# Two-layer trunk with convolution/S5 mixing, forget-gated attention, spatial gating and feed-forward

A Trainium2 kernel in Tile, and a series of changes to it. Each change is traced through the code, then its result is given.

The kernel carries 512 prompt and 32 decode tokens through two layers, with the columns cut into the two `HALVES` of 256 and 288. `phase` streams weight units: `prefetch` loads each by DMA and splits it into `wh` and `wl`, the products go to a PSUM tile, and with `lag=1` a consumer such as `c_in` drains each entry one step after it is issued. Each step calls `each(m_)` first and advances queued generators through `run`, first in first out, while `need` runs them until a tag is discarded. In `mixer_odd` the gate rows `FQ` and `FK`, which lie inside `uT`, are copied by `split_heads` into `QA` and `KA` for the attention pipeline. Reads and writes of tiles are ordered by dependencies tracked in program order, and tiles of one tag share that tag's slots.

## The inputs

The reference program's inputs, by name, type and shape:

~~~text
x_prompt: float32 [1, 512, 1024]
x_sample: float32 [1, 32, 1024]
p_prompt: float32 [2, 1, 512, 256]
p_sample: float32 [2, 1, 32, 256]
cache_conv_a: float32 [1, 1, 2, 512]
state_ssm_re: float32 [1, 1, 32, 64]
state_ssm_im: float32 [1, 1, 32, 64]
cache_k: float32 [1, 1, 256, 8, 64]
cache_v: float32 [1, 1, 256, 8, 64]
cache_logf: float32 [1, 1, 256, 8]
cache_ffn_conv: float32 [2, 1, 2, 5632]
g_mix_pre: float32 [2, 1024]
g_mix_post: float32 [2, 1024]
g_ffn_pre: float32 [2, 1024]
g_ffn_post: float32 [2, 1024]
w_even_in: float32 [1, 1024, 2048]
w_conv_a: float32 [1, 3, 512]
s5_a_re: float32 [1, 32, 64]
s5_a_im: float32 [1, 32, 64]
s5_log_dt: float32 [1, 32]
s5_b_re: float32 [1, 32, 64, 16]
s5_b_im: float32 [1, 32, 64, 16]
s5_c_re: float32 [1, 32, 16, 64]
s5_c_im: float32 [1, 32, 16, 64]
s5_d: float32 [1, 32, 16]
w_glu: float32 [1, 512, 512]
w_even_out: float32 [1, 1024, 1024]
w_odd_in: float32 [1, 1024, 2568]
b_forget: float32 [1, 8]
w_spatial: float32 [1, 8, 128, 128]
b_spatial: float32 [1, 8, 128]
g_gmlp_v: float32 [1, 512]
w_odd_out: float32 [1, 1024, 1024]
w_ffn_up: float32 [2, 1024, 5632]
w_ffn_conv: float32 [2, 3, 5632]
w_ffn_down: float32 [2, 2816, 1024]
w_ple: float32 [2, 256, 1024]
w_ple_gate: float32 [2, 1024, 1024]
~~~

## The kernel

This version passes the check below. Parts that the changes do not touch are left out, as marked.

~~~python
from contextlib import ExitStack
import numpy as np
import concourse.bass as bass
import concourse.tile as tile
from concourse import mybir
from concourse._compat import with_exitstack
F32 = mybir.dt.float32
F32R = mybir.dt.float32r
I32 = mybir.dt.int32
AF = mybir.ActivationFunctionType
OP = mybir.AluOpType
PSUM = bass.MemoryType.PSUM
D = 1024
SEQ = 512
DEC = 32
T = SEQ + DEC
S0 = SEQ
HALVES = ((0, 256), (256, T - 256))
NUP = 44
NG = 22
FF_PARTS = ((0, 8), (8, 16), (16, 22))
M = 137
SS0 = 129
MAGIC = 12582912.0
LOG2E = 1.4426950408889634
EPS = 1e-6
NEG = -1e30
PC = {}
def _pc(name, n):
    PC[name] = (PC["_n"], n)
    PC["_n"] += n
PC["_n"] = 0
for _n, _w in (("g_mix_pre", 16), ("g_mix_post", 16), ("g_ffn_pre", 16), ("g_ffn_post", 16),
               ("conv_a", 12), ("hist_a", 8), ("a_re", 16), ("a_im", 16),
               ("log_dt", 16), ("st_re", 16), ("st_im", 16), ("d", 16), ("b_forget", 1),
               ("g_gmlp", 4), ("conv_f", 264)):
    _pc(_n, _w)
NPRM = PC["_n"]
NPRM0 = PC["conv_f"][0]
NCST = 128 + 128 + 32
def units():
# ... lines 42 to 44 left out
    for layer in range(2):
# ... lines 46 to 49 left out
        u += [("w_ple%d" % layer, i, 8) for i in range(2)]
        u += [("w_gate%d" % layer, i, 8) for i in range(8)]
        if layer == 0:
            u += [("w_odd_in", i, 8) for i in range(20)]
            u += [("w_odd_out", i, 8) for i in range(8)]
    return u
@with_exitstack
def trunk_kernel(ctx: ExitStack, tc: tile.TileContext, A: dict):
    nc = tc.nc
    vec, act, pool_e, pe = nc.vector, nc.scalar, nc.gpsimd, nc.tensor
    const = ctx.enter_context(tc.tile_pool(name="const", bufs=1))
    main = ctx.enter_context(tc.tile_pool(name="main", bufs=1))
    small = ctx.enter_context(tc.tile_pool(name="small", bufs=2))
    mm = ctx.enter_context(tc.tile_pool(name="mm", bufs=3, space=PSUM))
    ulist = units()
    loaded = []
    wmain = ctx.enter_context(tc.tile_pool(name="wmain", bufs=4))
    wsc = {"extra": None, "base": 0, "end": 0, "ring": 4}
    def wscope(n, extra=None):
        wsc.update(extra=extra, base=wsc["end"], end=wsc["end"] + n, ring=4 if extra is None else 8)
    def prefetch(i):
        while len(loaded) <= min(i, wsc["end"] + 3, len(ulist) - 1):
            n, ex = len(loaded) - wsc["base"], wsc["extra"]
            if len(loaded) >= wsc["end"] or n < 4:
                ex = None
            wp = ex if ex is not None and n // 4 % 2 else wmain
            rp, rb = (ex, 1) if ex is not None and n % 3 == 2 else (wmain, 2)
            name, idx, K = ulist[len(loaded)]
            raw = rp.tile([128, 8, 128], F32, tag="raw", name="raw", bufs=rb)
            wh = wp.tile([128, 8, 128], F32R, tag="wh", name="wh", bufs=4)
            wl = wp.tile([128, 8, 128], F32R, tag="wl", name="wl", bufs=4)
            for k in range(0, K, 4) if not loaded else (0,):
                k = slice(k, k + 4 if not loaded else K)
                nc.sync.dma_start(raw[:, k], A[name][idx][:, k])
                act.activation(wh[:, k], raw[:, k], AF.Copy)
                vec.tensor_tensor(wl[:, k], raw[:, k], wh[:, k], op=OP.subtract)
            loaded.append((wh, wl))
    psc = {"extra": None, "st": None, "n": 0, "of": (7, 2)}
    def ps_tile():
        psc["n"] += 1
        p_ = psc["extra"] if psc["extra"] is not None and psc["n"] % psc["of"][0] % psc["of"][1] == 0 else mm
        return p_.tile([128, 512], F32, tag="mm", name="ps")
    ucur = [0]
    def take(n):
        i = ucur[0]
        ucur[0] += n
        return list(range(i, i + n))
# ... lines 97 to 105 left out
    waiting = set()
    def task(gen, *tags):
        waiting.update(tags)
        tasks.append(gen)
    def run(n=1):
        while n > 0 and tasks:
            try:
                n = 0 if next(tasks[0]) else n - 1
            except StopIteration:
                tasks.pop(0)
    def need(*tags):
        while any(t in waiting for t in tags):
            run()
    def finish():
        while tasks:
            run()
    def now(gen):
        try:
            while True:
                next(gen)
        except StopIteration as e:
            return e.value
    def phase(n, K, src, consume, delta=4, after=(None, None), each=None, rate=2, lag=1):
        us = take(n)
        seq = []
        for i in range(n + delta):
            if i < n:
                seq.append((0, i))
            if i >= delta:
                seq.append((1, i - delta))
        pend = []
        def drain():
            half, i, ps = pend.pop(0)
            need(("r", half))
            consume(half, i, ps[:, :HALVES[half][1]])
            if i == n - 1 and after[half] is not None:
                after[half]()
        for m_, (half, i) in enumerate(seq):
            if each is not None:
                each(m_)
            prefetch(us[i])
            need(("x", half))
            c0, w = HALVES[half]
            ps = ps_tile()
            xh, xl, off = src(half)
            mm_job(ps, us[i], range(K), xh, xl, off, w)
            if half == 1:
                prefetch(us[i] + wsc["ring"])
            elif m_ < delta:
                prefetch(us[0] + wsc["ring"] - 1)
            pend.append((half, i, ps))
            run(rate)
            while len(pend) > lag:
                drain()
        while pend:
            drain()
    prm = const.tile([128, NPRM], F32, tag="prm", name="prm")
    nc.sync.dma_start(prm[:, 0:NPRM0], A["prm"][:, 0:NPRM0])
    cst = const.tile([128, NCST], F32, tag="cst", name="cst")
# ... lines 165 to 167 left out
    ones = const.tile([128, 1], F32, tag="ones", name="ones")
    vec.memset(ones, 1.0)
    mhalf = const.tile([128, 4], F32, tag="mhalf", name="mhalf")
    zero = const.tile([128, 8], F32, tag="zero", name="zero")
    vec.memset(zero, 0.0)
    warm = mm.tile([128, 512], F32, tag="mm", name="warm")
# ... lines 174 to 178 left out
    def P(name, j=0, n=1):
        o, _ = PC[name]
        return prm[:, o + j:o + j + n]
    hca = const.tile([128, NUP, 2], F32, tag="hca", name="hca")
    hcs = const.tile([128, 2, NUP, 2], F32, tag="hcs", name="hcs")
    fout = const.tile([128, 2, NUP, 4], F32, tag="fout", name="fout")
    Xh = main.tile([128, 8, T], F32R, tag="xh", name="Xh")
    Xl = main.tile([128, 8, T], F32R, tag="xl", name="Xl")
    def new_h():
        return main.tile([128, 8, T], F32, tag="h", name="h")
    def src_x(half):
        return Xh, Xl, HALVES[half][0]
    UW = 9 * 34
    def block_view(U, half):
        if half == 0:
            return [U[:, j:j + 256] for j in range(3)]
        U3 = U[:, 0:UW].rearrange("p (b c) -> p b c", c=34)
        return [U3[:, :, j:j + 32] for j in range(3)]
    def like(t, half):
        return t if half == 0 else t.rearrange("p (b c) -> p b c", c=32)
    def on_pool(o, a):
        pool_e.tensor_copy(o, a)
    def on_act(o, a):
        act.activation(o, a, AF.Copy)
# ... lines 203 to 210 left out
    def ends(U, o, copy=on_pool):
        copy(o, U[:, 0:UW].rearrange("p (b c) -> p b c", c=34)[:, 7:9, 32:34])
    def taps(U, half, t, w):
        v, t = block_view(U, half), like(t, half)
        act.activation(t, v[2], AF.Copy, scale=w(2))
        vec.scalar_tensor_tensor(t, v[1], w(1), t, op0=OP.mult, op1=OP.add)
        vec.scalar_tensor_tensor(t, v[0], w(0), t, op0=OP.mult, op1=OP.add)
    class Stat:
        def __init__(self, half):
            self.half, self.ss = half, None
        def add(self, src, scale=None):
            w = HALVES[self.half][1]
            first = self.ss is None
            t = small.tile([128, T - 256], F32, tag="ss%d" % self.half if first else "sq", name="sq",
                           bufs=1 if first else 3)
            act.activation(t[:, :w], src, AF.Square)
            if first:
                self.ss = t
            else:
                vec.tensor_tensor(self.ss[:, :w], self.ss[:, :w], t[:, :w], op=OP.add)
        def fin(self, nfeat, out=None, ps=None):
# ... lines 232 to 234 left out
            rp = (psc["st"] or mm).tile([128, 512], F32, tag="mm", name="rp") if ps is None else ps
# ... lines 236 to 238 left out
            mc = small.tile([128, 4], F32, tag="mc", name="mc")
            vec.tensor_scalar(mc[:, :nb], pc[:, :nb], 1.0 / nfeat, EPS, op0=OP.mult, op1=OP.add)
            rc = small.tile([128, 4], F32, tag="rc", name="rc")
# ... lines 242 to 245 left out
            rB = out if out is not None else small.tile([128, T - 256], F32, tag="rB%d" % self.half,
# ... lines 247 to 249 left out
    def split_x(k, c0, n, src, g=None):
        xh_, xl_ = Xh[:, k, c0:c0 + n], Xl[:, k, c0:c0 + n]
        act.activation(xh_, src, AF.Copy, scale=1.0 if g is None else g)
        if g is None:
            vec.tensor_tensor(xl_, src, xh_, op=OP.subtract)
        else:
            vec.scalar_tensor_tensor(xl_, src, g, xh_, op0=OP.mult, op1=OP.subtract)
    def residual(half, h, y, st, gpost, gnext, rB=None):
        c0, w = HALVES[half]
        yield True
# ... lines 260 to 275 left out
        waiting.discard(("r", half))
    def out_proj(layer, h, y, rB):
        st = [Stat(0), Stat(1)]
        def c_out(half, j, ps):
            act.activation(y[half][:, j], ps, AF.Copy)
            st[half].add(y[half][:, j])
        def a_out(half):
            def f():
                task(residual(half, h, y[half], st[half], ("g_mix_post", layer),
                              ("g_ffn_pre", layer), rB), ("x", half), ("r", half))
            return f
        phase(8, 8, src_x, c_out, delta=6, after=(a_out(0), a_out(1)), rate=4)
    def tail(layer, h, next_g):
        fs = ExitStack()
        ff = fs.enter_context(tc.tile_pool(name="ff%d" % layer, bufs=2))
        wscope(8 + 2 * NG + 24 + 11, fs.enter_context(tc.tile_pool(name="wf%d" % layer, bufs=4)))
        psc["extra"] = fs.enter_context(tc.tile_pool(name="fp%d" % layer, bufs=4, space=PSUM))
        psc["of"] = (7, 2)
        psc["st"] = fs.enter_context(tc.tile_pool(name="fs%d" % layer, bufs=1, space=PSUM))
        def new_y():
            return [ff.tile([128, 8, w], F32, tag="y%d" % i, name="y", bufs=1)
                    for i, (_, w) in enumerate(HALVES)]
# ... lines 298 to 305 left out
        ps_r = ff.tile([128, 2, T - SEQ], F32, tag="psr", name="psr", bufs=1)
        nc.sync.dma_start(ps_r, A["ps"][layer])
        cg = [{}, {}]
        def conv_w(tap, ct):
            return P("conv_f", (layer * 3 + tap) * NUP + ct)
        st = [Stat(0), Stat(1)]
        for p, (f0, f1) in enumerate(FF_PARTS):
            gt = [[ff.tile([128, 8, w], F32R, tag="g%d%s" % (half, s), name="g%s" % s, bufs=1)
                   for s in "hl"] for half, (_, w) in enumerate(HALVES)]
            def c_up(half, i, ps, f0=f0, gt=gt):
# ... lines 316 to 318 left out
                U = ff.tile([128, UW], F32, tag="U", name="U", bufs=3)
# ... lines 320 to 323 left out
                t = ff.tile([128, T - 256], F32, tag="ct%d" % kind, name="t", bufs=2)
# ... lines 325 to 346 left out
            def a_down(half):
                def f():
                    task(residual(half, h, y[half], st[half], ("g_ffn_post", layer), None),
                         ("x", half), ("r", half))
                return f
# ... lines 352 to 358 left out
        pB = [[ff.tile([128, T - 256], F32R, tag="ct%d" % i, name="pB", bufs=2) for k in range(2)] for i in range(2)]
# ... lines 360 to 365 left out
        for half, (c0, w) in enumerate(HALVES):
            e = ff.tile([128, 8, w], F32, tag="g%dh" % half, name="e", bufs=1)
# ... lines 368 to 376 left out
        def c_gate(half, j, ps):
            c0, w = HALVES[half]
            hk = h[:, j, c0:c0 + w]
            t = ff.tile([128, T - 256], F32, tag="ct0", name="t", bufs=2)
# ... lines 381 to 389 left out
        def a_gate(half):
            def f():
                if next_g is None:
                    return
                task(next_x(half), ("x", half), ("r", half))
            return f
# ... lines 396 to 410 left out
    def mixer_even(h):
        ms = ExitStack()
        s5 = ms.enter_context(tc.tile_pool(name="s5", bufs=1))
        aux = ms.enter_context(tc.tile_pool(name="s5p", bufs=1, space=PSUM))
        psc["extra"] = ms.enter_context(tc.tile_pool(name="s5m", bufs=1, space=PSUM))
        psc["of"] = (4, 4)
        E = s5.tile([128, 2, 16, M], F32, tag="E", name="E")
        Bm = s5.tile([128, 2, 16, 128], F32, tag="Bm", name="Bm")
        Cm = s5.tile([128, 2, 16, 5, 32], F32, tag="Cm", name="Cm")
        Tm = s5.tile([128, 16, 128], F32, tag="Tm", name="Tm")
# ... lines 421 to 430 left out
        def pt(shape, name):
            return s5.tile(shape, F32, tag="pt", name=name, bufs=4)
        rB = [None, None]
        rB2 = [None, None]
        def norm(half):
# ... lines 436 to 450 left out
            st.ss = small.tile([128, T - 256], F32, tag="ss%d" % half, name="ss", bufs=1)
            vec.tensor_tensor(st.ss[:, :w], s2[:, 0], s2[:, 1], op=OP.add)
            rB[half] = yield from st.fin(D, ps=aux.tile([128, 512], F32, tag="y", name="rp", bufs=2))
            t = s5.tile([128, T - 256], F32, tag="rs%d" % half, name="rB2")
# ... lines 455 to 459 left out
        UV = {}
        def c_u(half, f, ps):
            if not UV:
                need(("r", 1))
                UV["UUh"] = main.tile([128, 2, 16 * M], F32, tag="h", name="UUh")
# ... lines 465 to 467 left out
            UU = UV["UU"]
# ... lines 469 to 479 left out
        sb = s5.tile([128, 32, 16], F32, tag="sb", name="sb")
        nsb = [0]
        def new():
            nsb[0] += 1
            return sb[:, nsb[0] - 1]
        def tt(a, b, op, out=None):
            o = new() if out is None else out
            vec.tensor_tensor(o, a, b, op=op)
            return o
        def ts(a, s1, op0, s2=None, op1=None, out=None):
            o = new() if out is None else out
            if op1 is None:
                vec.tensor_scalar(o, a, s1, None, op0=op0)
            else:
                vec.tensor_scalar(o, a, s1, s2, op0=op0, op1=op1)
            return o
        def sv(a, s, b, op0, op1, out=None):
            o = new() if out is None else out
            vec.scalar_tensor_tensor(o, a, s, b, op0=op0, op1=op1)
            return o
        def rnd(x, scale):
            k = ts(x, scale, OP.mult, MAGIC, OP.add)
            return ts(k, MAGIC, OP.subtract, out=k)
        def horner(r, cs, out=None):
            a = ts(r, float(cs[-1]), OP.mult, out=out)
            for c in cs[-2::-1]:
                sv(a, float(c), r, OP.add, OP.mult, out=a)
            return a
        it = s5.tile([128, 16], I32, tag="it", name="it", bufs=2)
# ... lines 509 to 516 left out
        pw = s5.tile([128, 5, 2, 16], F32, tag="pw", name="pw")
        pg = s5.tile([128, 2, 16, 3], F32, tag="pg", name="pg")
        ya = s5.tile([128, 4, T], F32, tag="ya", name="ya")
        seg = s5.tile([128, M], F32, tag="seg", name="seg")
# ... lines 521 to 523 left out
        K_ = {}
        def new2():
            nsb[0] += 2
            return sb[:, nsb[0] - 2:nsb[0]]
        def both(v):
            return v[:, None].to_broadcast([128, 2, 16])
        tmp = [new2(), new2()]
        def cmul(o, a, b, conj=False):
            tt(a, both(b[:, 0]), OP.mult, out=tmp[0])
            tt(a, both(b[:, 1]), OP.mult, out=tmp[1])
            tt(tmp[0][:, 0], tmp[1][:, 1], OP.add if conj else OP.subtract, out=o[:, 0])
            tt(tmp[0][:, 1], tmp[1][:, 0], OP.subtract if conj else OP.add, out=o[:, 1])
# ... lines 536 to 654 left out
        def prep_g(ch):
            q0 = 4 * ch
            G = pt([128, 2, 4, 4, 32], "G")
            g3[ch] = s5.tile([128, 2, 4, 32], F32, tag="g3", name="g3", bufs=2)
# ... lines 659 to 664 left out
            t = [s5.tile([128, 8, 3, 16], F32, tag="gt", name="gt", bufs=2) for _ in range(2)]
# ... lines 666 to 675 left out
            for r in range(2):
                ps = aux.tile([128, 512], F32, tag="y", name="tb", bufs=2)
# ... lines 678 to 682 left out
        def prep_t(ch):
            q0 = 4 * ch
            G = g3.pop(ch)
            ps = aux.tile([128, 512], F32, tag="y", name="tp", bufs=2)
# ... lines 687 to 698 left out
        so = s5.tile([128, 16, 4], F32, tag="so", name="so")
        SP = {}
        def front(s):
            q0 = 2 * s
            U4 = UV["U4"]
            ps = aux.tile([128, 2, 512], F32, tag="v", name="v")
# ... lines 705 to 730 left out
        def back(s):
# ... lines 732 to 734 left out
            ps = aux.tile([128, 512], F32, tag="y", name="yp", bufs=2)
# ... lines 736 to 762 left out
        def shuffle(back_, fs):
            f0, f1 = fs[0], fs[-1] + 1
            for blk in range(4):
                for j in range(4):
                    a = UV["UU"][blk * 32:blk * 32 + 32, f0:f1, j, :]
                    b = UV["U4"][j * 32:j * 32 + 32].rearrange("p (f b) m -> p f b m", b=4)[:, f0:f1, blk, :]
                    nc.sync.dma_start(a if back_ else b, b if back_ else a)
# ... lines 770 to 774 left out
        co = s5.tile([128, 4, 4], F32, tag="co", name="co")
        gct = [None, None]
        def c_a(half, i, ps):
            c0, w = HALVES[half]
            f, kind = i // 3, i % 3
            if kind == 0:
                gct[half] = small.tile([128, T - 256], F32, tag="ss%d" % half, name="gct", bufs=1)
                vec.tensor_tensor(gct[half][:, :w], ps, rB2[half], op=OP.mult)
            elif kind == 1:
                if half == 0:
                    XCs[f] = s5.tile([128, 258 + UW], F32, tag="XC", name="XC", bufs=2)
                XC = XCs[f][:, 258 * half:]
# ... lines 787 to 791 left out
            else:
                yv = ya[:, f, c0:c0 + w]
                vec.tensor_tensor(yv, ps, rB[half], op=OP.mult)
                t = small.tile([128, T - 256], F32, tag="sq", name="t", bufs=3)
                t = t[:, :w]
                taps(XCs[f][:, 258 * half:], half, t, lambda j: P("conv_a", 4 * j + f))
                vec.tensor_tensor(yv, yv, t, op=OP.mult)
        def a_a(half):
            def f():
                c0, w = HALVES[half]
                for k in range(4):
                    split_x(k, c0, w, ya[:, k, c0:c0 + w])
            return f
        nc.sync.dma_start(hcs, A["cache_ffn"])
        phase(12, 8, src_x, c_a, delta=2, after=(a_a(0), a_a(1)), rate=2, lag=2)
        nc.sync.dma_start(A["o_conva"], co)
        finish()
        nc.sync.dma_start(A["o_ssm"], so)
        GG = s5.tile([128, 2, 4, 4 * M], F32R, tag="E", name="GG")
        GG = [GG[:, 0], GG[:, 1]]
# ... lines 812 to 817 left out
        for jh in range(2):
            for o in range(4):
                ps = ps_tile()
                mm_job(ps, us[o // 2], range(4), GG[0], GG[1], jh * 2 * M, 2 * M, k0=4 * (o % 2))
                t = small.tile([128, 2 * M], F32, tag="sq", name="t", bufs=3)
# ... lines 823 to 830 left out
                    vec.scalar_tensor_tensor(xl_, tv[:, :, m0:m1], 0.5, xh_, op0=OP.mult, op1=OP.subtract)
        psc["extra"] = None
        ms.close()
    def mixer_odd(h, rB):
        ms = ExitStack()
        wscope(20)
        at = ms.enter_context(tc.tile_pool(name="at", bufs=1))
        aux = ms.enter_context(tc.tile_pool(name="atp", bufs=1, space=PSUM))
        def sc():
            return aux.tile([128, 512], F32, tag="sc", name="sc", bufs=3)
        def buf(name):
            return at.tile([128, SEQ], F32, tag="S", name=name, bufs=4)
        kT, qT, vT, uT = [at.tile([128, 4, T], F32, tag=n, name=n) for n in ("kT", "qT", "vT", "uT")]
        VD, ws = [], []
        VT = at.tile([128, 4, 512], F32, tag="VT", name="VT")
        VS = at.tile([32, 2, 512], F32, tag="VS", name="VS")
        kS = at.tile([128, 4, 288], F32, tag="kS", name="kS")
        vC = at.tile([128, 2, 512], F32, tag="vC", name="vC")
        bs = at.tile([128, 4, 128], F32, tag="bs", name="bs")
        FS = []
        Gs = []
        nid = at.tile([8, 8], F32, tag="nid", name="nid")
        FQ, FK = [uT[0:8, j:j + 2, 0:SEQ].bitcast(F32R) for j in (0, 2)]
        QA, KA = [[at.tile([128, 2, SEQ], F32R, tag="%s%d" % (n, p), name=n) for p in range(2)] for n in ("QA", "KA")]
        def gate_rows(hh):
            return 64 - hh * 64
        for p in range(2):
            for hh in range(2):
# ... lines 859 to 862 left out
                pool_e.memset(KA[p][o + 32:o + 64, hh].bitcast(F32), 0.0)
        lfs, lf, fa, fb = [uT[0:8, j] for j in range(4)]
        act.activation(nid, ident[0:8, 0:8], AF.Copy, scale=-1.0)
        nc.sync.dma_start(kS[:, :, 0:256], A["cache_k"])
        nc.sync.dma_start(vC, A["cache_v"])
        nc.sync.dma_start(lfs[:, 0:256], A["cache_logf"])
        nc.sync.dma_start(bs, A["b_spatial"])
        wf = buf("wf")[:, 0:256].rearrange("p (k c) -> p k c", k=8)
        nc.sync.dma_start(wf, A["w_forget"])
        vec.tensor_tensor(wf, wf, P("g_mix_pre", 8, 8)[:, :, None].to_broadcast([128, 8, 32]), op=OP.mult)
        fsum = at.tile([128, 8], F32, tag="fsum", name="fsum")
        vec.tensor_tensor(fsum, ident[:, 0:8], ident[:, 32:40], op=OP.add)
        for r in range(2, 4):
            vec.tensor_tensor(fsum, fsum, ident[:, 32 * r:32 * r + 8], op=OP.add)
        fp = {}
        def forget_in(half, step):
            c0, w = HALVES[half]
            if step == 0:
                fp[half] = sc()
                for k in range(8):
                    r = 32 * (k % 4)
                    pe.matmul(fp[half][r:r + 32, :w], wf[:, k], h[:, k, c0:c0 + w], start=(k < 4), stop=(k >= 4),
                              tile_position=(0, r))
            elif step == 1:
                need(("r", half))
                t = buf("ft")
                vec.tensor_tensor(t[:, :w], fp[half][:, :w], rB[half], op=OP.mult)
                fp[half] = t
            else:
                ps = sc()
                pe.matmul(ps[0:8, :w], fsum, fp[half][:, :w], start=True, stop=True)
                act.activation(lf[:, c0:c0 + w], ps[0:8, :w], AF.Copy)
                if half == 1:
                    forget()
                    task(forget_cols())
                    for a in later:
                        split_heads(*a)
        later = []
        st = [Stat(0), Stat(1)]
        vn = []
        def c_in(half, i, ps):
            c0, w = HALVES[half]
            j, kind = divmod(i, 3)
            if i == 12 and half == 0:
                VD.append(at.tile([128, 4, T], F32, tag="kT", name="VD"))
                spatial()
            if i < 12:
                dst = (kT, qT, vT)[kind]
            else:
                dst, j = (VD[0], i - 12) if i < 16 else (uT, i - 16)
            o = dst[:, j, c0:c0 + w]
            vec.scalar_tensor_tensor(o, ps, 0.125 if dst is qT else 1.0, rB[half], op0=OP.mult, op1=OP.mult)
            if half == 1 and dst is kT:
                pool_e.tensor_copy(kS[:, j, 256:288], kT[:, j, S0:T])
                if j == 3:
                    nc.sync.dma_start(A["o_k"], kT)
            if half == 1 and (dst is qT or dst is kT):
                if FS:
                    split_heads(j, dst is qT)
                else:
                    later.append((j, dst is qT))
            if half == 1 and dst is vT:
                if j == 3:
                    nc.sync.dma_start(A["o_v"], vT)
                task(values_t(j))
            if 12 <= i < 16:
                st[half].add(o)
                if j == 3:
                    task(norm_v(half))
            if dst is uT:
                task(gmlp(j, half))
        def spatial():
            w_ = at.tile([128, 8, 128], F32, tag="k2", name="ws", bufs=2)
            nc.sync.dma_start(w_, A["w_spatial"])
            pool_e.affine_select(w_, w_, pattern=[[0, 8], [1, 128]], compare_op=OP.is_ge, fill=0.0, base=0,
                                 channel_multiplier=-1)
            ws.append(w_)
        def values_t(i):
            yield True
            ps = sc()
            for b in range(4):
                pe.transpose(ps[:, b * 128:b * 128 + 128], vT[:, i, b * 128:b * 128 + 128], ident)
            act.activation(VT[:, :, i * 128:i * 128 + 128], ps.rearrange("p (b c) -> p b c", b=4), AF.Copy)
            ps = sc()
            pe.transpose(ps[:DEC, 0:128], vT[:, i, S0:T], ident)
            act.activation(VS[:, 0, i * 128:i * 128 + 128], ps[:DEC, 0:128], AF.Copy)
            blocks.extend([Head(i, b, 0), Head(i, b, 1)] for b in range(4))
            if i == 3:
                blocks.append([Sample(0), Sample(1)])
            yield
        def norm_v(half):
            c0, w = HALVES[half]
            yield True
            r = yield from st[half].fin(512, buf("rv"))
            for k in range(4):
                o = VD[0][:, k, c0:c0 + w]
                vec.scalar_tensor_tensor(o, o, P("g_gmlp", k), r, op0=OP.mult, op1=OP.mult)
            if half == 0:
                vn.append(at.tile([128, 4, 512], F32, tag="vT", name="VN"))
            else:
                nc.sync.dma_start(A["o_gv"], VD[0][:, :, S0:T])
            yield
            yield from to_tokens(VD[0], vn[0], VS[:, 1], range(2) if half == 0 else range(2, 5))
        def to_tokens(src, dst, dst_s, blocks):
            yield True
            for b in blocks:
                a, n = (b * 128, 128) if b < 4 else (S0, DEC)
                ps = sc()
                for i in range(4):
                    pe.transpose(ps[:n, i * 128:i * 128 + 128], src[:, i, a:a + n], ident)
                act.activation(dst[:, b] if b < 4 else dst_s, ps[:n], AF.Copy)
                yield
        def forget():
            x, a, b = lf, fa, fb
            F, Fs = buf("F"), buf("Fs")[0:8, 0:288]
            FS.append(Fs)
            vec.tensor_scalar(x, x, P("b_forget")[0:8], None, op0=OP.add)
            vec.tensor_scalar(a, x, 0.0, None, op0=OP.min)
            vec.tensor_scalar(b, x, 0.0, None, op0=OP.max)
            vec.tensor_tensor(b, a, b, op=OP.subtract)
            act.activation(b, b, AF.Exp)
            act.activation(b, b, AF.Ln, bias=1.0)
            vec.tensor_tensor(x, a, b, op=OP.subtract)
            nc.sync.dma_start(A["o_logf"], x)
            one = ones[0:8, 0:1]
            vec.tensor_tensor_scan(F[0:8], one.to_broadcast([8, SEQ]), x[:, 0:SEQ], 0.0, op0=OP.mult, op1=OP.subtract)
            act.activation(FK[:, 0], F[0:8], AF.Copy)
            vec.tensor_tensor(FK[:, 1], F[0:8], FK[:, 0], op=OP.subtract)
            vec.tensor_copy(lfs[:, 256:288], x[:, S0:T])
            vec.tensor_tensor_scan(Fs, one.to_broadcast([8, 288]), lfs[:, 0:288], 0.0,
                                   op0=OP.mult, op1=OP.subtract)
            act.activation(FQ[:, 0], F[0:8], AF.Copy, scale=-1.0)
            vec.tensor_tensor(FQ[:, 1], FK[:, 0], F[0:8], op=OP.subtract)
        def forget_cols():
            for _ in range(4):
                yield True
            Fs = FS[0]
            pick = buf("pick")[0:8, 0:256]
            act.activation(pick.rearrange("p (h q) -> p h q", q=32),
                           ident[0:8, 0:8][:, :, None].to_broadcast([8, 8, 32]), AF.Copy)
            for g in range(2):
                ps = sc()
                pe.matmul(ps[:, 0:288], pick[:, 128 * g:128 * g + 128], Fs, start=True, stop=True)
                for r in range(4):
                    h_ = 4 * g + r
                    pe.matmul(ps[32 * r:32 * r + 32, 288:289], Fs[:, 256:288], nid[:, h_:h_ + 1],
                              start=True, stop=True, tile_position=(0, 32 * r))
                Gs.append(at.tile([128, 289], F32, tag="Gs%d" % g, name="Gs"))
                act.activation(Gs[g], ps[:, 0:289], AF.Copy)
            yield
        def normalize(S, n, src=None):
            mx = at.tile([128, 4], F32, tag="mx", name="mx", bufs=4)
            src = S if src is None else src
            vec.tensor_reduce(mx[:, 1:2], src[:, :n], axis=mybir.AxisListType.X, op=OP.max, negate=True)
            act.activation(S[:, :n], src[:, :n], AF.Exp, bias=mx[:, 1:2], accum_out=mx[:, 2:3])
            vec.reciprocal(mx[:, 3:4], mx[:, 2:3])
            act.activation(S[:, :n], S[:, :n], AF.Copy, scale=mx[:, 3:4])
        av = {}
        QB, KB = {}, {}
        def split_heads(i, isq):
            A, B = (QA if isq else KA)[i % 2], at.tile([128, 2, SEQ], F32R, tag="q2" if isq else "k2", name="B", bufs=2)
            src = (qT if isq else kT)[:, i, 0:SEQ]
            lo = at.tile([128, SEQ], F32R, tag="S", name="lo", bufs=4) if isq else None
            for hh in range(2):
                s = slice(hh * 64, hh * 64 + 64)
                act.activation(A[s, hh], src[s], AF.Copy)
                vec.tensor_tensor(lo[s] if isq else B[s, hh], src[s], A[s, hh], op=OP.subtract)
                if isq:
                    act.activation(B[s, hh], src[s], AF.Copy)
            for hh in range(2):
                s, o = slice(hh * 64, hh * 64 + 64), gate_rows(hh)
                nc.gpsimd.dma_start(B[o:o + 64, hh], lo[s] if isq else A[s, hh])
                h_ = 2 * i + hh
                o2 = o if isq else o + 32
                nc.gpsimd.dma_start(A[o2:o2 + 2, hh], (FQ if isq else FK)[h_:h_ + 1])
            (QB if isq else KB)[i] = B
        blocks = []
        NB = 17
        def pipe():
            for t in range(NB + 2):
                if t >= 2:
                    blocks[t - 2][0].values(blocks[t - 2][1])
                if t < NB:
                    ps = [x.products() for x in blocks[t]]
                    for x, p_ in zip(blocks[t], ps):
                        x.softmax(p_)
                if 1 <= t < NB + 1:
                    blocks[t - 1][0].turn()
                yield
                if 1 <= t < NB + 1:
                    blocks[t - 1][1].turn()
                yield
        class Head:
            def __init__(self, i, b, hh):
                self.i, self.b, self.hh, self.h = i, b, hh, 2 * i + hh
                self.s = slice(hh * 64, hh * 64 + 64)
                self.n = (b + 1) * 128
            def products(self):
                i, b, hh, n = self.i, self.b, self.hh, self.n
                ps = sc()
                pe.matmul(ps[:, :n], QA[i % 2][:, hh, b * 128:n], KA[i % 2][:, hh, 0:n], start=True, stop=False)
                pe.matmul(ps[:, :n], QB[i][:, hh, b * 128:n], KB[i][:, hh, 0:n], start=False, stop=True)
                return ps
            def softmax(self, ps):
                b, n = self.b, self.n
                S = self.S = buf("S")
                vec.tensor_tensor(ps[:, b * 128:n], ps[:, b * 128:n], mask_p, op=OP.add)
                normalize(S, n, ps)
            def turn(self):
                pp = aux.tile([128, 512], F32, tag="pp", name="pp", bufs=1)
                for k in range(self.b + 1):
                    pe.transpose(pp[:, k * 128:k * 128 + 128], self.S[:, k * 128:k * 128 + 128], ident)
                self.pT = at.tile([128, SEQ], F32, tag="pT", name="pT", bufs=2)
                act.activation(self.pT[:, :self.n], pp[:, :self.n], AF.Copy)
            def values(self, other):
                i, b = self.i, self.b
                if b == 0:
                    av[i] = aux.tile([128, 512], F32, tag="av", name="av", bufs=1)
# ... lines 1081 to 1088 left out
        class Sample:
            def __init__(self, g):
                self.g, self.h = g, 8 + g
# ... lines 1092 to 1100 left out
            def softmax(self, ps):
                g = self.g
                S = self.S = buf("S")
                vec.scalar_tensor_tensor(S[:, 0:288], Gs[g][:, 0:288], Gs[g][:, 288:289], ps[:, 0:288],
                                         op0=OP.add, op1=OP.add)
                vec.tensor_tensor(S[:, 256:288], S[:, 256:288], mask_s, op=OP.add)
                normalize(S, 288)
            def turn(self):
                pp = aux.tile([128, 512], F32, tag="pp", name="pp", bufs=1)
                for k, n in ((0, 128), (1, 128), (2, 32)):
                    pe.transpose(pp[:n, k * 128:k * 128 + 128], self.S[:, k * 128:k * 128 + n], ident)
                self.pT = at.tile([128, SEQ], F32, tag="pT", name="pT", bufs=2)
                act.activation(self.pT[:, 0:256], pp[:, 0:256], AF.Copy)
                act.activation(self.pT[0:32, 256:384], pp[0:32, 256:384], AF.Copy)
            def values(self, other):
                av_ = aux.tile([128, 512], F32, tag="av", name="av", bufs=1)
                for x in (self, other):
                    for r in range(0, 4, 2):
                        for k in range(3):
                            n = 128 if k < 2 else 32
                            v_ = vC[:, k] if k < 2 else VS[:, 0]
                            for hh in range(2):
                                h_ = 4 * x.g + r + hh
                                pe.matmul(av_[hh * 64:hh * 64 + 64, h_ // 2 * 32:h_ // 2 * 32 + 32],
                                          v_[:, h_ * 64:h_ * 64 + 64],
                                          x.pT[:n, k * 128 + 32 * (r + hh):k * 128 + 32 * (r + hh) + 32],
                                          start=(k == 0), stop=(k == 2), tile_position=(0, hh * 64))
                act.activation(qT[:, :, S0:T], av_[:, 0:128].rearrange("p (i q) -> p i q", i=4), AF.Copy)
        def gmlp(i, half):
            ps = sc()
            for c in range(3 if half == 1 else 2):
                for hh in range(2):
# ... lines 1133 to 1135 left out
                    if c < 2:
                        pe.matmul(ps[s, c * 128:c * 128 + 128], vn[0][:, 2 * half + c, d], ws[0][:, h_],
                                  start=True, stop=True, tile_position=(0, hh * 64))
                    else:
                        pe.matmul(ps[s, 256:288], VS[:, 1, d], ws[0][0:32, h_, 0:32], start=True, stop=True,
                                  tile_position=(0, hh * 64))
            t = buf("t")
            vec.tensor_tensor(t[:, 0:256].rearrange("p (c t) -> p c t", c=2),
                              ps[:, 0:256].rearrange("p (c t) -> p c t", c=2),
                              bs[:, i][:, None, :].to_broadcast([128, 2, 128]), op=OP.add)
            u_ = uT[:, i, half * 256:half * 256 + 256]
            vec.tensor_tensor(u_, u_, t[:, 0:256], op=OP.mult)
            if half == 1:
                vec.tensor_tensor(t[:, 256:288], ps[:, 256:288], bs[:, i, 0:32], op=OP.add)
                vec.tensor_tensor(uT[:, i, S0:T], uT[:, i, S0:T], t[:, 256:288], op=OP.mult)
            yield
        def split(half, ks):
            c0, w = HALVES[half]
            for k in ks:
                src = qT if k < 4 else uT
                split_x(k, c0, w, src[:, k % 4, c0:c0 + w])
                if k % 2:
                    yield
            if ks[-1] == 7 or half == 1:
                waiting.discard(("x", half))
        attention = pipe()
        steps = [0]
        def each(n):
            for half, step in {0: [(0, 0)], 1: [(0, 1)], 2: [(0, 2), (1, 0)], 3: [(1, 1)], 4: [(1, 2)]}.get(n, ()):
                forget_in(half, step)
            want = min(int(max(0, n - 8) * 123 / 100), 2 * NB + 4)
            while steps[0] < want and (steps[0] < 2 * len(blocks) or len(blocks) == NB):
                next(attention)
                steps[0] += 1
        phase(20, 8, src_x, c_in, delta=2, each=each)
        each(100)
        task(split(0, range(8)), ("x", 0))
        task(split(1, range(8)), ("x", 1))
        finish()
        ms.close()
    wscope(18)
    h = new_h()
    for half, (c0, w) in enumerate(HALVES):
        for k0 in range(0, 8, 2 if half == 0 else 4):
            k = slice(k0, k0 + (2 if half == 0 else 4))
            nc.sync.dma_start(h[:, k, c0:c0 + w], A["x"][:, k, c0:c0 + w])
            prefetch(0)
        if half == 0:
            prefetch(2)
            nc.sync.dma_start(cst, A["cst"])
    nc.sync.dma_start(prm[:, NPRM0:], A["prm"][:, NPRM0:])
    mixer_even(h)
    h, rB = tail(0, None, ("g_mix_pre", 1))
    mixer_odd(h, rB)
    tail(1, h, None)
def host_arrays(inp):
    f = {k: np.asarray(v) for k, v in inp.items()}
    A = {}
    def feat(x):
        return np.ascontiguousarray(x.T.reshape(-1, 128, x.shape[0]).transpose(1, 0, 2))
    A["x"] = feat(np.concatenate([f["x_prompt"][0], f["x_sample"][0]]))
    A["p"] = np.stack([feat(f["p_prompt"][l, 0]).reshape(128, 8, 128) for l in range(2)])
    A["ps"] = np.stack([feat(f["p_sample"][l, 0]) for l in range(2)])
    def blocks(w, cols=None):
        K, N = w.shape
        b = w.reshape(K // 128, 128, N // 128, 128).transpose(2, 1, 0, 3)
        return np.ascontiguousarray(b if cols is None else b[cols])
    def quads(w):
        b = blocks(w)
        n, _, k, _ = b.shape
        m = 8 // k
        return np.ascontiguousarray(b.reshape(n // m, m, 128, k, 128).transpose(0, 2, 1, 3, 4)
                                    .reshape(n // m, 128, 8, 128))
    order = [12, 13, 14, 15]
    for i in range(4):
        order += [4 + i, 8 + i, i]
    A["w_even_in"] = blocks(f["w_even_in"][0], order)
    A["w_glu"] = quads(f["w_glu"][0])
    A["w_even_out"] = blocks(f["w_even_out"][0])
    wi = f["w_odd_in"][0]
    z = np.zeros((D, 24), np.float32)
    A["w_forget"] = np.ascontiguousarray(
        np.concatenate([wi[:, 1536:1544], z], axis=1).reshape(8, 128, 32).transpose(1, 0, 2))
    parts = []
    for i in range(0, 512, 128):
        parts += [wi[:, a + i:a + i + 128] for a in (512, 0, 1024)]
    A["w_odd_in"] = blocks(np.concatenate(parts + [wi[:, 2056:2568], wi[:, 1544:2056]], axis=1))
    A["w_odd_out"] = blocks(f["w_odd_out"][0])
    for l in range(2):
# ... lines 1225 to 1231 left out
        A["w_gate%d" % l] = blocks(f["w_ple_gate"][l])
    prm = np.zeros((128, NPRM), np.float32)
    def put(name, a):
        o, n = PC[name]
        prm[:, o:o + n] = a
    def cols(v):
        return v.reshape(-1, 128).T
    def gp(v):
        return v.reshape(16, 2, 64).transpose(1, 2, 0).reshape(128, 16)
    for n in ("g_mix_pre", "g_mix_post", "g_ffn_pre", "g_ffn_post"):
        put(n, cols(f[n]))
    put("conv_a", cols(f["w_conv_a"][0]))
# ... lines 1244 to 1250 left out
    put("d", np.tile(f["s5_d"][0].reshape(16, 32).T, (4, 1)))
# ... lines 1252 to 1254 left out
    i = np.arange(128)
    cst = np.zeros((128, NCST), np.float32)
    cst[:, 0:128] = np.eye(128)
    cst[:, 128:256] = np.where(i[None, :] <= i[:, None], 0.0, NEG)
# ... lines 1259 to 1261 left out
    def gpc(v):
        return v.reshape(16, 2, 64, 16).transpose(1, 2, 0, 3).reshape(128, 16, 16)
    A["cache_k"] = feat(f["cache_k"][0, 0].reshape(256, 512))
    A["cache_v"] = np.ascontiguousarray(f["cache_v"][0, 0].reshape(2, 128, 512).transpose(1, 0, 2))
    A["cache_logf"] = np.ascontiguousarray(f["cache_logf"][0, 0].T)
# ... lines 1267 to 1275 left out
OUTS = {"o_y": (128, 8, T), "o_conva": (128, 4, 4), "o_ssm": (128, 16, 4), "o_k": (128, 4, T),
        "o_v": (128, 4, T), "o_logf": (8, T), "o_gv": (128, 4, DEC), "o_ffn": (128, 2, NUP, 4)}
def host_results(o):
    def tok(a):
        return np.ascontiguousarray(a.transpose(2, 1, 0).reshape(a.shape[2], -1))
# ... lines 1281 to 1285 left out
    def head(a):
        return a.reshape(1, 1, -1, 8, 64)
# ... lines 1288 to 1291 left out
def kernel(**inputs):
    import concourse.bacc as bacc
    from concourse.bass_utils import run_bass_kernel_spmd
    H = host_arrays(inputs)
    nc = bacc.Bacc("TRN2", target_bir_lowering=False, num_devices=1)
    A = {n: nc.dram_tensor("in_" + n, a.shape, F32, kind="ExternalInput").ap() for n, a in H.items()}
    for n, shape in OUTS.items():
        A[n] = nc.dram_tensor("out_" + n, shape, F32, kind="ExternalOutput").ap()
# ... lines 1300 to 1305 left out
~~~

## The check

Each version is built for the chip and then run in the instruction-level simulator with its race detector on. The run must end, and the outputs must be finite and agree with the reference within bounds. A version can fail by a data race (a PSUM bank conflict among them), a semaphore race, a deadlock, NaN or inf, wrong values, a read of memory that it has not written, or a refusal by the build. The simulator fills memory that was never written with NaN and refuses most reads of bytes that still belong to an earlier tile. Tile gives a tile its slot at its first write; tiles of one tag take their slots in the order in which the code first writes them, while other ready work may be reordered; a deadlock over slots is found when the kernel is built.

## Change 1, to the kernel above

This one passes the check and is taken as given; some later changes start from it.

~~~diff
--- before.py
+++ after.py
@@ -895,9 +895,6 @@
                 if half == 1:
                     forget()
                     task(forget_cols())
-                    for a in later:
-                        split_heads(*a)
-        later = []
         st = [Stat(0), Stat(1)]
         vn = []
         def c_in(half, i, ps):
@@ -917,10 +914,7 @@
                 if j == 3:
                     nc.sync.dma_start(A["o_k"], kT)
             if half == 1 and (dst is qT or dst is kT):
-                if FS:
-                    split_heads(j, dst is qT)
-                else:
-                    later.append((j, dst is qT))
+                split_heads(j, dst is qT)
             if half == 1 and dst is vT:
                 if j == 3:
                     nc.sync.dma_start(A["o_v"], vT)
~~~

## Change 2, on top of change 1

~~~diff
--- before.py
+++ after.py
@@ -1155,8 +1155,8 @@
         attention = pipe()
         steps = [0]
         def each(n):
-            for half, step in {0: [(0, 0)], 1: [(0, 1)], 2: [(0, 2), (1, 0)], 3: [(1, 1)], 4: [(1, 2)]}.get(n, ()):
-                forget_in(half, step)
+            if n < 6:
+                forget_in(n // 3, n % 3)
             want = min(int(max(0, n - 8) * 123 / 100), 2 * NB + 4)
             while steps[0] < want and (steps[0] < 2 * len(blocks) or len(blocks) == NB):
                 next(attention)
~~~

The change spreads the six `forget_in` steps over the first six calls of `each`, one per call, instead of overlapping the two halves within five calls. Two things are to be checked: whether the `sc` and `S` slots held through `fp` are freed for the tiles that follow, and whether `forget()` has written `FK` before `c_in` first calls `split_heads` for a `kT` block.

`forget_in(n // 3, n % 3)` gives half 0 calls 0, 1, 2 and half 1 calls 3, 4, 5. Step 0 of a half writes one `sc` tile, step 1 reads it into an `ft` tile of tag "S", and step 2 reads that `ft`. Across calls `fp` keeps one live tile at a time, beside `wf` until call 3, against three `sc` slots and four "S" slots. Those slots are freed.

`phase` orders its entries (0,0), (0,1), (0,2), (1,0). Entry (1,0) has index 3, so `c_in` receives it in step 4, after `each(4)`, which now runs only `forget_in(1, 1)`. `forget()` sits in `forget_in(1, 2)`, reached at `each(5)`.

In step 4 `split_heads(0, False)` therefore copies `FK[h_:h_ + 1]` into `KA[0]` ahead of `forget()`. `FK` is `uT[0:8, 2:4, 0:SEQ]`, while the writes so far went to `lfs` and `lf`, in blocks 0 and 1 of `uT`. The DMA reads `uT` bytes that still belong to earlier tiles of `tail`. On a chip, too, stale bytes would reach the gate rows.

Verdict: it reads memory that it has not written, or goes out of bounds.

Result: the version read memory that it had not written, or went out of bounds.

~~~text
RuntimeError: Attempt to read data for sbuf tensor uT_8395 (id: 749) accessed memory that's potentially conflicting with
  - gl_4503 (line 313, id: 411)
  - gl_6219 (line 313, id: 551)
  - e_7681 (line 367, id: 686)
~~~

## Change 3, on top of change 1

~~~diff
--- before.py
+++ after.py
@@ -50,7 +50,7 @@
         u += [("w_ple%d" % layer, i, 8) for i in range(2)]
         u += [("w_gate%d" % layer, i, 8) for i in range(8)]
         if layer == 0:
-            u += [("w_odd_in", i, 8) for i in range(20)]
+            u += [("w_odd_in", i, 8) for i in range(21)]
             u += [("w_odd_out", i, 8) for i in range(8)]
     return u
 @with_exitstack
@@ -831,9 +831,9 @@
                     vec.scalar_tensor_tensor(xl_, tv[:, :, m0:m1], 0.5, xh_, op0=OP.mult, op1=OP.subtract)
         psc["extra"] = None
         ms.close()
-    def mixer_odd(h, rB):
+    def mixer_odd(rB):
         ms = ExitStack()
-        wscope(20)
+        wscope(21)
         at = ms.enter_context(tc.tile_pool(name="at", bufs=1))
         aux = ms.enter_context(tc.tile_pool(name="atp", bufs=1, space=PSUM))
         def sc():
@@ -847,7 +847,7 @@
         kS = at.tile([128, 4, 288], F32, tag="kS", name="kS")
         vC = at.tile([128, 2, 512], F32, tag="vC", name="vC")
         bs = at.tile([128, 4, 128], F32, tag="bs", name="bs")
-        FS = []
+        F, Fs = buf("F"), buf("Fs")[0:8, 0:288]
         Gs = []
         nid = at.tile([8, 8], F32, tag="nid", name="nid")
         FQ, FK = [uT[0:8, j:j + 2, 0:SEQ].bitcast(F32R) for j in (0, 2)]
@@ -867,46 +867,24 @@
         nc.sync.dma_start(vC, A["cache_v"])
         nc.sync.dma_start(lfs[:, 0:256], A["cache_logf"])
         nc.sync.dma_start(bs, A["b_spatial"])
-        wf = buf("wf")[:, 0:256].rearrange("p (k c) -> p k c", k=8)
-        nc.sync.dma_start(wf, A["w_forget"])
-        vec.tensor_tensor(wf, wf, P("g_mix_pre", 8, 8)[:, :, None].to_broadcast([128, 8, 32]), op=OP.mult)
-        fsum = at.tile([128, 8], F32, tag="fsum", name="fsum")
-        vec.tensor_tensor(fsum, ident[:, 0:8], ident[:, 32:40], op=OP.add)
-        for r in range(2, 4):
-            vec.tensor_tensor(fsum, fsum, ident[:, 32 * r:32 * r + 8], op=OP.add)
-        fp = {}
-        def forget_in(half, step):
-            c0, w = HALVES[half]
-            if step == 0:
-                fp[half] = sc()
-                for k in range(8):
-                    r = 32 * (k % 4)
-                    pe.matmul(fp[half][r:r + 32, :w], wf[:, k], h[:, k, c0:c0 + w], start=(k < 4), stop=(k >= 4),
-                              tile_position=(0, r))
-            elif step == 1:
-                need(("r", half))
-                t = buf("ft")
-                vec.tensor_tensor(t[:, :w], fp[half][:, :w], rB[half], op=OP.mult)
-                fp[half] = t
-            else:
-                ps = sc()
-                pe.matmul(ps[0:8, :w], fsum, fp[half][:, :w], start=True, stop=True)
-                act.activation(lf[:, c0:c0 + w], ps[0:8, :w], AF.Copy)
-                if half == 1:
-                    forget()
-                    task(forget_cols())
         st = [Stat(0), Stat(1)]
         vn = []
         def c_in(half, i, ps):
             c0, w = HALVES[half]
-            j, kind = divmod(i, 3)
-            if i == 12 and half == 0:
+            if i == 0:
+                vec.tensor_tensor(lf[:, c0:c0 + w], ps[0:8], rB[half][0:8], op=OP.mult)
+                if half == 1:
+                    forget()
+                    task(forget_cols())
+                return
+            j, kind = divmod(i - 1, 3)
+            if i == 13 and half == 0:
                 VD.append(at.tile([128, 4, T], F32, tag="kT", name="VD"))
                 spatial()
-            if i < 12:
+            if i < 13:
                 dst = (kT, qT, vT)[kind]
             else:
-                dst, j = (VD[0], i - 12) if i < 16 else (uT, i - 16)
+                dst, j = (VD[0], i - 13) if i < 17 else (uT, i - 17)
             o = dst[:, j, c0:c0 + w]
             vec.scalar_tensor_tensor(o, ps, 0.125 if dst is qT else 1.0, rB[half], op0=OP.mult, op1=OP.mult)
             if half == 1 and dst is kT:
@@ -919,7 +897,7 @@
                 if j == 3:
                     nc.sync.dma_start(A["o_v"], vT)
                 task(values_t(j))
-            if 12 <= i < 16:
+            if 13 <= i < 17:
                 st[half].add(o)
                 if j == 3:
                     task(norm_v(half))
@@ -968,8 +946,6 @@
                 yield
         def forget():
             x, a, b = lf, fa, fb
-            F, Fs = buf("F"), buf("Fs")[0:8, 0:288]
-            FS.append(Fs)
             vec.tensor_scalar(x, x, P("b_forget")[0:8], None, op0=OP.add)
             vec.tensor_scalar(a, x, 0.0, None, op0=OP.min)
             vec.tensor_scalar(b, x, 0.0, None, op0=OP.max)
@@ -990,7 +966,6 @@
         def forget_cols():
             for _ in range(4):
                 yield True
-            Fs = FS[0]
             pick = buf("pick")[0:8, 0:256]
             act.activation(pick.rearrange("p (h q) -> p h q", q=32),
                            ident[0:8, 0:8][:, :, None].to_broadcast([8, 8, 32]), AF.Copy)
@@ -1155,13 +1130,11 @@
         attention = pipe()
         steps = [0]
         def each(n):
-            for half, step in {0: [(0, 0)], 1: [(0, 1)], 2: [(0, 2), (1, 0)], 3: [(1, 1)], 4: [(1, 2)]}.get(n, ()):
-                forget_in(half, step)
-            want = min(int(max(0, n - 8) * 123 / 100), 2 * NB + 4)
+            want = min(int(max(0, n - 9) * 123 / 100), 2 * NB + 4)
             while steps[0] < want and (steps[0] < 2 * len(blocks) or len(blocks) == NB):
                 next(attention)
                 steps[0] += 1
-        phase(20, 8, src_x, c_in, delta=2, each=each)
+        phase(21, 8, src_x, c_in, delta=2, each=each)
         each(100)
         task(split(0, range(8)), ("x", 0))
         task(split(1, range(8)), ("x", 1))
@@ -1180,7 +1153,7 @@
     nc.sync.dma_start(prm[:, NPRM0:], A["prm"][:, NPRM0:])
     mixer_even(h)
     h, rB = tail(0, None, ("g_mix_pre", 1))
-    mixer_odd(h, rB)
+    mixer_odd(rB)
     tail(1, h, None)
 def host_arrays(inp):
     f = {k: np.asarray(v) for k, v in inp.items()}
@@ -1207,10 +1180,8 @@
     A["w_glu"] = quads(f["w_glu"][0])
     A["w_even_out"] = blocks(f["w_even_out"][0])
     wi = f["w_odd_in"][0]
-    z = np.zeros((D, 24), np.float32)
-    A["w_forget"] = np.ascontiguousarray(
-        np.concatenate([wi[:, 1536:1544], z], axis=1).reshape(8, 128, 32).transpose(1, 0, 2))
-    parts = []
+    z = np.zeros((D, 120), np.float32)
+    parts = [wi[:, 1536:1544], z]
     for i in range(0, 512, 128):
         parts += [wi[:, a + i:a + i + 128] for a in (512, 0, 1024)]
     A["w_odd_in"] = blocks(np.concatenate(parts + [wi[:, 2056:2568], wi[:, 1544:2056]], axis=1))
~~~

The change computes the forget-gate logits as a padded first unit of `w_odd_in`, consumed in `c_in`, and removes `forget_in` and its separate weights. Two things are to be checked: whether the unit counts, the column order from `host_arrays` and the shifted indices in `c_in` agree for all 21 units, and whether `forget()` writes `F`, `Fs`, `FQ` and `FK` before `split_heads` and `forget_cols` read them.

`units()`, `wscope(21)` and `phase(21, ...)` all count 21. `host_arrays` joins 8 + 120 columns, twelve blocks of 128 and twice 512 columns: 2688, or 21 blocks. Block 0 holds the gates, read as `ps[0:8]`. Blocks 1 to 12 come from offsets 512, 0, 1024 in turn, matching `(kT, qT, vT)[kind]` under `divmod(i - 1, 3)`. Blocks 13 to 16 go to `VD[0]` and 17 to 20 to `uT`. The `st` range is 13 to 16, and j = 3 at i = 16 queues `norm_v` after the last `VD[0]` block. All 21 agree.

Entry (0,0) is drained in step 1 and (1,0), index 3, in step 4, so `lf` is complete when `forget()` runs there. It writes `F`, `FK`, `Fs` and `FQ`, then `forget_cols` is queued. The first second-half `kT` entry (1,1) is drained in step 6 and the first such `qT` entry in step 8, both later. `F` and `Fs` take slots at their scans, the first two of four. The last `split_heads`, for (1,11), comes in step 26; `c_in` overwrites `uT` from step 33. With `n - 9`, and no other task queued, the last products of i = 0 on `KA[0]` and of i = 1 on `KA[1]` are issued at `each(15)` and `each(22)`, ahead of the rewrites in steps 18 and 24.

Verdict: it passes the check.

Result: the version passed the check.

## Change 4, on top of change 3

~~~diff
--- before.py
+++ after.py
@@ -964,8 +964,7 @@
             act.activation(FQ[:, 0], F[0:8], AF.Copy, scale=-1.0)
             vec.tensor_tensor(FQ[:, 1], FK[:, 0], F[0:8], op=OP.subtract)
         def forget_cols():
-            for _ in range(4):
-                yield True
+            yield True
             pick = buf("pick")[0:8, 0:256]
             act.activation(pick.rearrange("p (h q) -> p h q", q=32),
                            ident[0:8, 0:8][:, :, None].to_broadcast([8, 8, 32]), AF.Copy)
~~~

The change makes `forget_cols` yield once instead of four times before it builds `pick` and computes `Gs`. Two things are to be checked: whether the first write of `pick` among the tag `S` tiles leaves an order of slots that cannot deadlock against `F`, `Fs` and `lo`, and whether the matmuls in `forget_cols` read `Fs` only after the scan in `forget()` has written it.

`c_in` calls `forget()` for (1,0) in step 4, and the two scans make `F` and `Fs` the first tag "S" tiles, out of four slots. `task(forget_cols())` follows. `run` always advances `tasks[0]`: the first `next` yields True and ends that run, and the second builds `pick`. `values_t(0)`, which creates the blocks whose softmax takes score tiles, is queued by (1,3) in step 10, behind `forget_cols`. So only `F`, `Fs` and `lo` tiles can precede `pick`. `F` is last read by the write of `FQ[:, 1]` in `forget()`, and each `lo` by the DMAs of its own `split_heads`. With `Fs` held, three slots remain, and all their releases are issued ahead of `pick`. No circle can form.

`forget()` has returned before `forget_cols` is queued, so `vec.tensor_tensor_scan(Fs, ...)` precedes the matmuls on `Fs` in program order at any number of yields. The tracked dependency makes TensorE wait for that scan. `nid` is written before `phase` starts and `pick` just before its matmuls. `Gs` is complete before the `Sample` block, which `values_t(3)` appends, can read it.

Verdict: it passes the check.

Result: the version passed the check.
